# A change to a kernel

A Trainium2 kernel in Tile. Each change is traced through the code before it is run; then its result is given, and at the end why.

## The inputs

From the reference program:

~~~python
D_MODEL = 1024
BATCH = 1
SEQ = 1024
DEPTH = 1
DA_HEADS = 8
DA_HEAD_DIM = 64
DA_V_DIM = 2 * DA_HEAD_DIM
DA_QK_WIDTH = 2 * DA_HEADS * DA_HEAD_DIM
DA_WIDTH = DA_HEADS * DA_V_DIM
GLA_HEADS = 4
GLA_K_DIM = 128
GLA_V_DIM = 256
GLA_QK_WIDTH = GLA_HEADS * GLA_K_DIM
GLA_WIDTH = GLA_HEADS * GLA_V_DIM
GLA_GATE_RANK = 16
GLA_GATE_NORMALIZER = 16.0
GLA_CHUNK = 64
MIX_WIDTH = DA_WIDTH + GLA_WIDTH
Q_BLOCK = 128
NORM_EPS = 1e-6
IN_SPLITS = (DA_QK_WIDTH, DA_QK_WIDTH, DA_WIDTH, DA_WIDTH,
             GLA_QK_WIDTH, GLA_QK_WIDTH, GLA_WIDTH, GLA_WIDTH, GLA_GATE_RANK)
IN_WIDTH = sum(IN_SPLITS)
kernel_name = "hymba_diffattn_gla_sandwich"
_drawn_inputs = setup_inputs
def setup_inputs(seed: int = 0) -> dict:
    key = jax.random.key(seed)
    ks = jax.random.split(key, 14)
    f32 = jnp.float32
    L = DEPTH
    return {
        "x": jax.random.normal(ks[0], (BATCH, SEQ, D_MODEL), f32),
        "pre_norm_g": 1.0 + 0.02 * jax.random.normal(ks[1], (L, D_MODEL), f32),
        "post_norm_g": 1.0 + 0.02 * jax.random.normal(ks[2], (L, D_MODEL), f32),
        "w_in": jax.random.normal(ks[3], (L, D_MODEL, IN_WIDTH), f32) * D_MODEL ** -0.5,
        "w_gk_up": jax.random.normal(ks[4], (L, GLA_GATE_RANK, GLA_QK_WIDTH), f32) * GLA_GATE_RANK ** -0.5,
        "b_gk": 0.01 * jax.random.normal(ks[5], (L, GLA_QK_WIDTH), f32),
        "lambda_q1": 0.1 * jax.random.normal(ks[6], (L, DA_HEAD_DIM), f32),
        "lambda_k1": 0.1 * jax.random.normal(ks[7], (L, DA_HEAD_DIM), f32),
        "lambda_q2": 0.1 * jax.random.normal(ks[8], (L, DA_HEAD_DIM), f32),
        "lambda_k2": 0.1 * jax.random.normal(ks[9], (L, DA_HEAD_DIM), f32),
        "attn_subln_g": 1.0 + 0.02 * jax.random.normal(ks[10], (L, DA_V_DIM), f32),
        "gla_norm_g": 1.0 + 0.02 * jax.random.normal(ks[11], (L, GLA_V_DIM), f32),
        "w_out": jax.random.normal(ks[12], (L, MIX_WIDTH, D_MODEL), f32) * MIX_WIDTH ** -0.5,
    }
def setup_inputs(seed=0):
    import zlib
    import numpy as np
    out = dict(_drawn_inputs(seed))
    spreads = {}
    factors = {'post_norm_g': 3.944,
     'b_gk': 8.0,
     'lambda_q1': 4.685,
     'lambda_k2': 8.0,
     'attn_subln_g': 5.6,
     'gla_norm_g': 5.111}
    for name, (base, spread) in spreads.items():
        noise = np.random.default_rng([zlib.crc32(name.encode()), seed]).standard_normal(out[name].shape)
        drawn = base * np.exp(spread * noise) if base else spread * noise
        out[name] = __import__('jax').numpy.asarray(drawn.astype(out[name].dtype))
    for name, factor in factors.items():
        out[name] = (out[name] * factor).astype(out[name].dtype)
    return out
~~~

## The kernel

This version passes the check below. Parts that the changes do not touch are left out, as marked.

~~~python
from contextlib import ExitStack
import concourse.bass as bass
import concourse.tile as tile
from concourse import mybir
from concourse.masks import make_identity
from concourse._compat import with_exitstack
F32 = mybir.dt.float32
F32R = mybir.dt.float32r
AF = mybir.ActivationFunctionType
ALU = mybir.AluOpType
PSUM = bass.MemoryType.PSUM
P = 128
S = 1024
D = 1024
NT = S // P
KT = D // P
HB = 4
DA_HEADS = 8
GLA_HEADS = 4
# ... lines 20 to 22 left out
QA, KA, VA, GA, QB, KB, VB, GB, GKL = 0, 1024, 2048, 3072, 4096, 4608, 5120, 6144, 7168
# ... lines 24 to 26 left out
def hymba_kernel(
# ... lines 28 to 32 left out
    w_in: bass.AP,
# ... lines 34 to 43 left out
):
    nc = tc.nc
    act, dve, pool, pe, sp = nc.scalar, nc.vector, nc.gpsimd, nc.tensor, nc.sync
    def fp(t):
        return t.bitcast(F32)
    def cols(half):
        return slice(half * 512, half * 512 + 512)
# ... lines 51 to 57 left out
    pool.memset(fp(ones), 1.0)
# ... lines 59 to 71 left out
    qk_d = {
        n: [tc.dram_tile([2, 2, 64, S], F32, name=f"{n}{h}_d") for h in range(DA_HEADS)]
        for n in "qk"
    }
    v_d = [tc.dram_tile([2, P, NT, P], F32, name=f"v{h}_d") for h in range(DA_HEADS)]
    g_d = [tc.dram_tile([P, S], F32, name=f"g{h}_d") for h in range(DA_HEADS)]
    gq_d = [tc.dram_tile([3, P, S], F32, name=f"gq{g}_d") for g in range(GLA_HEADS)]
    gv_d = [tc.dram_tile([2, P, NT, P], F32, name=f"gv{g}_d") for g in range(GLA_HEADS)]
# ... lines 80 to 87 left out
    free = list(range(8))
    def take_bank(shape, name):
        i = free.pop(0)
        return bank(i, shape, name), i
    def mm(*a, **k):
        tc.keep_in_program_order(pe.matmul(*a, **k))
    def tr(dst, src):
        tc.keep_in_program_order(pe.transpose(dst, src, ident))
    edge = ctx.enter_context(tc.tile_pool(name="edge", bufs=1, side="right"))
    pool.memset(edge.tile([P, 120], F32, name="edge"), 0.0)
    hw = ctx.enter_context(tc.tile_pool(name="hw", bufs=1, side="right", reuse_waits="tile"))
    hpool_cm = tc.tile_pool(name="hpool", bufs=1, side="right")
    hpool = hpool_cm.__enter__()
    H = {}
    def block(n):
        if n not in H:
            pool_h, pieces = (hpool, 1) if n in ("s3", "s4") else (hw, 2)
            H[n] = [
                [
                    pool_h.tile(
                        [P, HB // pieces, 512], F32R, tag=f"{n}_{part}{i}", name=f"{n}_{part}"
                    )
                    for i in range(pieces)
                ]
                for part in ("hi", "lo")
            ]
        return H[n]
    def at(part, j):
        per = HB // len(part)
        return part[j // per][:, j % per]
    for n in ("h11", "h12"):
        block(n)
    kp = ctx.enter_context(tc.tile_pool(name="kp", bufs=1))
    ap_cm = tc.tile_pool(name="ap", bufs=1)
    ap = ap_cm.__enter__()
    def t2k(tag, bufs, name, dt=F32, shape=(P, 512)):
        return ap.tile(list(shape), dt, tag=tag, name=name, bufs=bufs)
    def t_c(name):
        return t2k("c", 4, name)
# ... lines 127 to 171 stand in the diff
        if i < 4:
            act_ins, dve_ins = normed[0]
            with tc.issue_after(act_ins.ins), tc.issue_after(dve_ins.ins):
# ... lines 175 to 240 stand in the diff
        if kind in ("QA", "KA"):
            h = n + unit
            ending = made[0] > len(order) - LEAD
            tag, bufs = ("raw", 4) if ending and order[made[0] - 1][1] == 7 else ("st", 2)
            st = ap.tile([P, 2, 512], F32R, tag=tag, name="qk_st", bufs=bufs)
            scale = -0.125 if kind == "QA" else 1.0
            act.activation(st[:, 0], c, AF.Copy, scale=scale)
            dve.scalar_tensor_tensor(st[:, 1], c, scale, fp(st[:, 0]), ALU.mult, ALU.subtract)
            d = qk_d["q" if kind == "QA" else "k"][h]
            for m in range(2):
                rows = slice(64 * m, 64 * m + 64)
# ... lines 252 to 271 stand in the diff
            act.activation(g, g, AF.Ln, bias=1.0)
            act.activation(g, g, AF.Exp, scale=-1.0)
            dve.tensor_tensor(g, c, g, ALU.mult)
            d = g_d[n + unit] if kind == "GA" else gg_d[n][unit]
            sp.dma_start(d[:, cs], g)
        elif kind == "QB":
            g = n + unit
            e_q, _ = decs[g]
            q = ap.tile([P, 2, 512], F32, tag="st", name="gq_st", bufs=2)
            dve.scalar_tensor_tensor(q[:, 0], c, QSCALE, e_q[:, cs], ALU.mult, ALU.mult)
            dve.tensor_tensor(
                q[:, 1].rearrange("p (n i) -> p n i", i=P),
                q[:, 0].rearrange("p (n i) -> p n i", i=P),
                dsteps[g][:, half * 4 : half * 4 + 4].unsqueeze(2).to_broadcast([P, 4, P]),
                ALU.mult,
            )
            sp.dma_start(gq_d[g][0:2, :, cs].rearrange("t p s -> p t s"), q)
        else:
            g = n + unit
# ... lines 291 to 302 stand in the diff
        if n in (1, 2, 4, 5):
            b[name], b["i" + name] = take_bank([P, 512], name)
# ... lines 305 to 310 stand in the diff
        if n == 1:
            snap("s1", ps)
        elif n == 2:
            done(0, 0, ps, b["s1"])
            free.append(b["iy"])
        elif n == 6:
            snap("s2", ps)
        elif n == 7:
            snap("s3", ps)
            free.append(b["ix"])
            done(1, 1, b["z"], b["s3"])
            done(1, 0, b["y"], b["s3"])
            free.append(b["iy"])
# ... lines 324 to 330 stand in the diff
        return kp.tile([P, S], F32, tag=("k0", "k1", "q0", "q1")[dec_n[0] % 4], name=name)
    xs, x2 = [], []
    def load_x(st):
        if st < 4:
            if st % 2 == 0:
                tag = ("s3_hi0", "s3_lo0")[st // 2]
                x2.append(hpool.tile([P, 2, D], F32, tag=tag, name="x2"))
            xt = x2[-1][:, st % 2, :]
        else:
            xt = t_dec("xt")
        sp.dma_start(xt, x[0, st * P : (st + 1) * P, :])
        xs.append(xt)
    def scale_x(st, cs):
        x_cs = xs[st][:, cs]
        pool.tensor_scalar(x_cs, x_cs, norms[st], 1.0, ALU.mult, ALU.mult)
    norms, normed = {}, []
    def norm_x(*sts):
        n = len(sts)
        ssq = const.tile([P, 4, n], F32, tag=f"ssq{sts[0]}", name="ssq", bufs=1)
        for i, st in enumerate(sts):
            junk = hw.tile([P, D], F32, tag=("s2_hi0", "s2_lo0")[st % 2], name="junk")
            ins = act.activation(
                junk, xs[st], AF.Square, scale=D**-0.5, accum_out=ssq[:, 0, i : i + 1]
            )
            if n == 1:
                tc.keep_in_program_order(ins)
        normed[:] = [rstd(nc, ssq[:, :, :n], eps_t, tc.keep_in_program_order if n == 1 else None)]
        for i, st in enumerate(sts):
            norms[st] = ssq[:, 1, i : i + 1]
            if n == 1:
                scale_x(st, cols(0))
            else:
                scale_x(st, slice(0, D))
    for st in range(4):
        load_x(st)
    sp.dma_start(pre_g, pre_norm_g[0].rearrange("(k p) -> p k", p=P))
    load_raw(0)
    for st in range(4, 8):
# ... lines 369 to 375 stand in the diff
    for st in range(4):
        scale_x(st, cols(1))
    def put(ps, k, dst, j):
        hi, lo = dst
        act.activation(at(hi, j), ps, AF.Copy, scale=pre_g[:, k : k + 1])
        dve.scalar_tensor_tensor(
            at(lo, j), ps, pre_g[:, k : k + 1], fp(at(hi, j)), ALU.mult, ALU.subtract
        )
    f1 = [hpool.tile([P, HB, 512], F32, tag=f"s4_{n}0", name=f"f1{n}") for n in ("hi", "lo")]
    def first(h):
        ps = [take_bank([P, 512], "xT") for _ in range(HB)]
        for i in range(4):
            for j in range(HB):
                k = h * HB + j
                tr(ps[j][0][:, i * P : (i + 1) * P], xs[i][:, k * P : (k + 1) * P])
        hi, lo = H[("h11", "h12")[h]]
        for j in range(HB):
            put(ps[j][0], h * HB + j, (hi, lo), j)
            if h:
                act.activation(f1[h][:, j], ps[j][0], AF.Copy, scale=pre_g[:, h * HB + j : h * HB + j + 1])
            else:
                pool.tensor_tensor(f1[h][:, j], fp(at(hi, j)), fp(at(lo, j)), ALU.add)
            free.append(ps[j][1])
    def parts(n, j, f):
        hi, lo = block(n)
        act.copy(at(hi, j), f)
        dve.tensor_tensor(at(lo, j), f, fp(at(hi, j)), ALU.subtract)
    def blocks(j):
        pss = []
        for k in (j, j + HB):
            ps, i = take_bank([P, 512], "xT")
            for n in range(4):
                tr(ps[:, n * P : (n + 1) * P], xs[4 + n][:, k * P : (k + 1) * P])
            pss.append(ps)
            free.append(i)
        k = j + HB
        h21 = t_c("h21")
        act.activation(h21, pss[0], AF.Copy, scale=pre_g[:, j : j + 1])
        put(pss[1], k, block("h22"), j)
        s1 = t_c("s1")
        dve.scalar_tensor_tensor(s1, pss[1], pre_g[:, k : k + 1], h21, ALU.mult, ALU.add)
        parts("s1", j, s1)
        h11 = f1[0][:, j]
        dve.tensor_tensor(h21, h11, h21, ALU.subtract)
        dve.tensor_tensor(h11, s1, h11, ALU.subtract)
        parts("s2", j, h11)
        parts("s3", j, h21)
    made = [0]
# ... lines 424 to 426 left out
    def wo_step(n):
        if n in (1, 5) and wo_open:
            e, dh, raw = wo_open.pop()
            hi = t2k("c", 4, "wo_hi", F32R)
            act.copy(hi, raw)
            lo = raw.bitcast(F32R)
            dve.tensor_tensor(lo, raw, fp(hi), ALU.subtract)
            for t, src in enumerate((hi, lo)):
                sp.dma_start(wod[e][t][:, cols(dh)], fp(src))
        if n in (1, 6) and wo_todo:
            e, dh = wo_todo.pop(0)
            raw = ap.tile([P, 512], F32, tag="t4", name="wo_raw", bufs=1)
            sp.dma_start(raw, w_out[0, e * P : (e + 1) * P, cols(dh)])
            wo_open.append((e, dh, raw))
    def go(n):
        for _ in range(n):
            i = made[0]
            if i == len(order):
                return
            made[0] = i + 1
            for a in range(4):
                prepare(i + a)
            step(i)
            if order[i][0] > EARLY:
                wo_step(order[i][1])
            if fill and next(fill[0], 0) == 0:
                fill.pop(0)
    prepare(0)
# ... lines 455 to 465 stand in the diff
    go(3)
    s4 = [kp.tile([P, 2, 512], F32, tag=f"k{i}", name="s4") for i in range(2)]
    for j in range(HB):
        dve.tensor_tensor(s4[j // 2][:, j % 2], f1[1][:, j], f1[0][:, j], ALU.subtract)
    for j in range(HB):
        parts("s4", j, s4[j // 2][:, j % 2])
    gkl = kp.tile([P, S], F32R, tag="ks0", name="gkl")
    ku = kp.tile([P, 2, 512], F32R, tag="ks1", name="ku")
    up, keep = ku[:, 0], fp(ku)[:, 1]
    def low_rank():
        R = GK_RANK
        pool.memset(keep, 1.0)
        pool.memset(keep.rearrange("p (c i) -> p c i", i=64)[:, :, 0:1], 0.0)
        gk_up = t_c("gk_up")[:R]
        sp.dma_start(gk_up, w_gk_up[0])
        wl2 = kp.tile([P, KT + HB, 64], F32R, tag="q0", name="wl2")
        wd = t_c("wd").rearrange("p (k r) -> p k r", r=R)
        wd, wl = wd[:, KT : KT + HB], wd[:, :KT]
        sp.dma_start(wl, w_in[0, :, GKL : GKL + GK_RANK].rearrange("(k p) c -> p k c", p=P))
        pool.memset(fp(wl2), 0.0)
        dve.tensor_tensor(wd, wl[:, HB:], wl[:, :HB], ALU.subtract)
        for dst, src in ((wl2[:, :KT], wl), (wl2[:, KT:], wd)):
            dve.tensor_copy(dst[:, :, :R], src)
            dve.tensor_tensor(dst[:, :, 32 : 32 + R], src, fp(dst[:, :, :R]), ALU.subtract)
        pool.memset(fp(gkl), 0.0)
        pool.memset(fp(up), 0.0)
        dve.tensor_copy(up[0:R], gk_up)
        dve.tensor_copy(up[32 : 32 + R], gk_up)
        dve.tensor_tensor(up[64 : 64 + R], gk_up, fp(up[0:R]), ALU.subtract)
        dve.tensor_tensor(up[96 : 96 + R], gk_up, fp(up[0:R]), ALU.subtract)
        go(2)
        for half in range(2):
            cs = cols(half)
            ps, i = take_bank([P, 512], "gkl_ps")
            terms = ((0, "h11"), (HB, "h12")) if half == 0 else ((0, "s1"), (KT, "h22"))
            for part in range(2):
                for o, n in terms:
                    for k in range(HB):
                        mm(
                            ps[:64], wl2[:, o + k, :], at(H[n][part], k),
                            start=(part == 0 and o == 0 and k == 0),
                            stop=(part == 1 and o != 0 and k == HB - 1),
                        )
            free.append(i)
            low = t_c("low")[:R]
            act.copy(low, ps[32 : 32 + R])
            dve.tensor_tensor(low, low, ps[:R], ALU.add)
            dve.tensor_copy(gkl[0:R, cs], low)
            dve.tensor_copy(gkl[64 : 64 + R, cs], low)
            dve.tensor_tensor(gkl[32 : 32 + R, cs], low, fp(gkl[0:R, cs]), ALU.subtract)
            dve.tensor_tensor(gkl[96 : 96 + R, cs], low, fp(gkl[0:R, cs]), ALU.subtract)
            go(1)
    def decay(g):
        b, t = t_dec("b"), t_dec("t")
        for half in range(2):
            cs = cols(half)
            ps, i = take_bank([P, 512], "gk")
            mm(ps, up[:, g * P : (g + 1) * P], gkl[:, cs], start=True, stop=True)
            act.activation(t[:, cs], ps, AF.Abs, bias=bgk[:, g : g + 1])
            dve.tensor_scalar(b[:, cs], ps, bgk[:, g : g + 1], 0.0, ALU.add, ALU.min)
            free.append(i)
        act.activation(t, t, AF.Exp, scale=-1.0)
        act.activation(t, t, AF.Ln, bias=1.0)
        dve.tensor_tensor(t, b, t, ALU.subtract)
        for half in range(2):
            cs = cols(half)
            dve.tensor_tensor_scan(b[:, cs], keep, t[:, cs], 0.0, ALU.mult, ALU.add)
        b4 = b.rearrange("p (n c i) -> p n c i", c=2, i=64)
        dstep = dsteps[g]
        last = const.tile([P, NT, 2], F32, tag="last", name="last", bufs=2)
        dve.tensor_copy(last, b4[:, :, :, 63])
        dve.tensor_tensor(
            b4[:, :, 0, :], b4[:, :, 0, :],
            last[:, :, 0:1].to_broadcast([P, NT, 64]), ALU.subtract,
        )
        dve.tensor_copy(dstep[:, 0:1], last[:, 0, 0:1])
        dve.tensor_tensor(dstep[:, 1:], last[:, 1:, 0], last[:, :-1, 1], ALU.add)
        act.activation(dstep, dstep, AF.Exp, scale=1.0 / 16)
# ... lines 544 to 550 stand in the diff
    decay(0)
    go(3)
    decay(1)
    sp.dma_start(sub_g, attn_subln_g[0].rearrange("(p o) -> p o", o=1))
    dve.tensor_scalar(sub_g, sub_g, 1.0 - LAM_INIT, None, ALU.mult)
    sp.dma_start(gla_g, gla_norm_g[0].rearrange("(t p) -> p t", p=P))
    lam4 = t_c("lam4").rearrange("p (a b) -> p a b", b=128)[:, :, :64]
    for i, src in enumerate((lambda_q1, lambda_k1, lambda_q2, lambda_k2)):
        sp.dma_start(lam4[:, i, :], src[0:1, :].to_broadcast([P, 64]))
    for i in range(2):
        dve.tensor_tensor(lam4[:, 2 * i, :], lam4[:, 2 * i, :], lam4[:, 2 * i + 1, :], ALU.mult)
        dve.tensor_reduce(lams[:, i : i + 1], lam4[:, 2 * i, :], mybir.AxisListType.X, ALU.add)
    act.activation(lams, lams, AF.Exp)
    dve.tensor_tensor(lam, lams[:, 0:1], lams[:, 1:2], ALU.subtract)
    dve.tensor_scalar(lam, lam, LAM_INIT, None, ALU.add)
    go(order.index((7, 2)) - made[0])
    go(2)
    decay(2)
    go(3)
    decay(3)
    def mean_square(os, tile):
        sq = tile("sq")
        act.activation(sq, os[0], AF.Square)
        for o in os[1:]:
            sq2 = tile("sq")
            act.activation(sq2, o, AF.Square)
            dve.tensor_tensor(sq, sq, sq2, ALU.add)
        return sq
    loaded = {}
    def gla_loads(g, half):
        if g < GLA_HEADS and (g, half) not in loaded:
            cs = cols(half)
            kq = kp.tile([P, 2, 512], F32, tag="q0", name="kq")
            v = kp.tile([P, 2, 4, P], F32, tag="k0", name="gv")
            qd = kp.tile([P, 512], F32, tag="q1", name="gqd")
            sp.dma_start(kq[:, 0], gq_d[g][2, :, cs])
            sp.dma_start(kq[:, 1], gq_d[g][0, :, cs])
            for t in range(2):
                sp.dma_start(v[:, t], gv_d[g][t, :, half * 4 : half * 4 + 4, :])
            sp.dma_start(qd, gq_d[g][1, :, cs])
            loaded[g, half] = kq, v, qd
        return loaded.get((g, half))
    def gla(g):
        u = None
        for half in range(2):
            cs = cols(half)
            kq, v, qd = gla_loads(g, half)
            gates = kp.tile([P, 2, 512], F32, tag="ks1", name="gg")
            yield
            o = kp.tile([P, 2, 512], F32, tag="ks0", name="go")
            an = kp.tile([P, 2, 4, P], F32, tag="k1", name="gan")
            a, kn = an[:, 0], an[:, 1]
            pa, ib = take_bank([P, 4, P], "pa")
            for i in range(4):
                c = slice(i * P, i * P + P)
                mm(pa[:, i, :], kq[:, 0, c], kq[:, 1, c], start=True, stop=True)
            free.append(ib)
            act.copy(a, pa)
# ... lines 609 to 612 left out
            pk, ib = take_bank([P, 4, P], "pk")
            for i in range(4):
                tr(pk[:, i, :], kq[:, 0, i * P : i * P + P])
            free.append(ib)
            act.copy(kn, pk)
# ... lines 618 to 620 left out
            for m in range(2):
                us = [u]
                kv, ib = take_bank([P, 2, 256], "kv")
                n = half * 4 + 2 * m
                for i in range(min(2, NT - 1 - n)):
                    for t in range(2):
                        mm(
# ... lines 628 to 630 left out
                for i in range(min(2, NT - 1 - n)):
# ... lines 632 to 634 left out
                    else:
                        dve.scalar_tensor_tensor(
                            u, u1, dsteps[g][:, n + i : n + i + 1], kv[:, i], ALU.mult, ALU.add
                        )
                    us.append(u)
                free.append(ib)
                yield
                po, ib = take_bank([P, 2, 256], "gpo")
                for i in range(2):
                    c = slice((2 * m + i) * P, (2 * m + i + 1) * P)
                    for t in range(2):
                        oc = po[:, t, i * P : (i + 1) * P]
                        mm(
# ... lines 648 to 650 left out
                        if us[i] is not None:
                            mm(oc, us[i][:, t * P : (t + 1) * P], qd[:, c], start=False, stop=True)
                act.copy(o[:, :, m * 256 : m * 256 + 256], po)
                free.append(ib)
                yield
            gla_loads(*((g, 1) if half == 0 else (g + 1, 0)))
            sq = mean_square([o[:, 0], o[:, 1]], t_c)
            hl = kp.tile([P, 2, 512], F32R, tag="k1", name="sq_hl")
            act.copy(hl[:, 0], sq)
            dve.tensor_tensor(hl[:, 1], sq, fp(hl[:, 0]), ALU.subtract)
# ... lines 661 to 663 left out
            ms, ib = take_bank([P, 512], "gms")
            for i in range(2):
                mm(ms, ones, hl[:, i], start=(i == 0), stop=(i == 1))
            r = t_c("r")
            act.activation(r, ms, AF.Ln, bias=eps_t, scale=1.0 / 256)
            free.append(ib)
            act.activation(r, r, AF.Exp, scale=-0.5)
            m_hi = gates.bitcast(F32R)
            for t in range(2):
# ... lines 673 to 676 left out
                act.copy(m_hi[:, t], o[:, t])
                m_lo = o[:, t].bitcast(F32R)
                dve.tensor_tensor(m_lo, o[:, t], fp(m_hi[:, t]), ALU.subtract)
                for i, src in enumerate((m_hi[:, t], m_lo)):
                    sp.dma_start(
                        mixe[half * 4 : half * 4 + 4, i, :, 2 * g + t, :].rearrange("s p c -> p s c"),
                        fp(src).rearrange("p (s c) -> p s c", c=P),
                    )
            yield
    def chain(*streams):
        for st in streams:
            yield from st
    def load_qk(h, n, half):
        if h % 2 and half == 0 and n != "q":
            t = smps[0].tile([P, 2, 512], F32R, tag=f"{n}0", name=f"{n}0")
        else:
            t = kp.tile([P, 2, 512], F32R, tag=f"{n}{half}", name=f"{n}{half}")
        for m in range(2):
            d = qk_d["q" if n == "q" else "k"][h][m, :, :, cols(half)]
            if n != "ks":
                sp.dma_start(fp(t[:, m]), d.rearrange("t p s -> (t p) s"))
            else:
                for i in range(2):
                    sp.dma_start(fp(t[64 * i : 64 * i + 64, m]), d[1 - i])
        qk[h, n, half] = t
    qk, smps = {}, []
    go(order.index((11, 5)) - made[0])
    fill.append(chain(*(gla(g) for g in range(GLA_HEADS))))
    go(len(order) - made[0] - LEAD)
    for _ in fill[0] if fill else ():
        pass
    fill.clear()
    for n in ("q", "k", "ks"):
        load_qk(0, n, 1)
        if n != "q":
            load_qk(0, n, 0)
    load_qk(0, "q", 0)
    E, wo = D // P, {}
    md = mixd.rearrange("(e p) s -> p e s", p=P)
    def weights(e):
        i = e % 8
        wo[e] = [
            hw.tile(
                [P, D], F32R, tag=f"{('h11', 'h12', 's1', 'h22')[i // 2]}_{n}{i % 2}", name=f"wo_{n}"
            )
            for n in ("hi", "lo")
        ]
        for t in range(2):
            ins = sp.dma_start(fp(wo[e][t]), wod[e][t])
# ... lines 726 to 728 left out
    def mix_tiles():
        n_mix[0] += 1
        return [
            hw.tile([P, 8, P], F32R, tag=f"s2_{n}{n_mix[0] % 2}", name=f"m_{n}")
            for n in ("hi", "lo")
        ]
    def mix(st):
        part = mix_tiles()
        for t in range(2):
            ins = sp.dma_start(fp(part[t]), mixe[st, t])
            if st < 2:
                tc.keep_in_program_order(ins)
        return part
    for e in range(E, E + 4):
        weights(e)
    go(2)
    mix0 = mix(0)
    go(3)
    weights(E + 4)
# ... lines 748 to 755 stand in the diff
    assert len(order_b) == 8
    SC, TR, PO, Y = order_b[:3], order_b[3:5], order_b[5], order_b[6:]
    def merge(*streams):
        now = [st[0] for st in streams]
        live = [iter(st[3]) for st in streams]
        until = [None] * len(streams)
        while any(live):
            ready = [i for i, it in enumerate(live) if it and (until[i] is None or until[i]())]
            i = min(ready, key=lambda i: now[i])
            now[i] = max(now[i], min(now[k] for k in ready))
            c = next(live[i], None)
            until[i] = None
            if c is None:
                live[i] = None
            elif callable(c):
                until[i] = c
            else:
                begin, end, cost, _ = streams[i]
# ... lines 774 to 776 left out
    smps.append(smp)
    pp = ctx.enter_context(tc.tile_pool(name="pp", bufs=1, side="right", reuse_waits="tile"))
# ... lines 779 to 781 left out
    def load_v(h):
        v = [smp.tile([P, NT, P], F32R, tag=f"v{t}", name=f"v{t}", bufs=2) for t in range(2)]
        for t in range(2):
            sp.dma_start(fp(v[t]), v_d[h][t])
# ... lines 786 to 794 left out
    def scores(h, qb):
        n = (qb + 1) * P
        qc = slice(qb % 4 * P, qb % 4 * P + P)
        st = const.tile([P, 6], F32, tag="stt", name="stt", bufs=4)
        p0 = pp.tile([P, n], F32, tag=f"p0_{qb}", name="p0", bufs=1)
        p1 = smp.tile([P, S], F32, tag="p1", name="p1", bufs=2)
        for m, p in enumerate((p0, p1)):
            q = qk[h, "q", qb // 4][:, m, qc]
            parts = parts_of(n)
            for i, (a, b) in enumerate(parts):
                sc = sc_bank("sc", [P, 512])
                for j, name in enumerate(("k", "ks")):
                    for half in range(2):
                        lo, hi = max(a, half * 512), min(b, half * 512 + 512)
                        if lo < hi:
                            mm(
                                sc[:, lo - a : hi - a], q,
                                qk[h, name, half][:, m, lo - half * 512 : hi - half * 512],
# ... lines 813 to 816 left out
                dve.tensor_tensor_reduce(
                    p[:, a:e], sc[:, : e - a],
                    maskt[:, NZ + P - (e - a) :] if last else maskt[:, : e - a],
                    1.0, 3e38 if i == 0 else st[:, 4 + m : 5 + m], ALU.add, ALU.min,
# ... lines 821 to 828 left out
                if last and m:
                    dve.reciprocal(st[:, 4:6], st[:, 2:4])
                    pool.tensor_scalar(
                        p1[:, :n], p1[:, :n], st[:, 5:6], lam, ALU.mult, ALU.mult
                    )
                    dve.scalar_tensor_tensor(
                        p0[:, :n], p0[:, :n], st[:, 4:5], p1[:, :n], ALU.mult, ALU.subtract
                    )
                    w[h, qb] = p0
                    c += 0.25 + n / 1024 * 1.4
                yield c
    def all_scores():
        for h in range(DA_HEADS):
            for qb in range(NT - 1, -1, -1):
# ... lines 843 to 845 left out
                if qb == 4 and h + 1 < DA_HEADS:
                    for n in ("q", "k", "ks"):
                        load_qk(h + 1, n, 1)
                    for n in ("k", "ks"):
                        load_qk(h + 1, n, 0)
            if h + 1 < DA_HEADS:
                load_qk(h + 1, "q", 0)
        scored.append(True)
    def values(h, j, v, o):
        yield lambda: (h, 2 * j) in w
        po = bank(PO, [P, 256], "po")
        def turn(g):
            n = 512 if g < j else 384
            pt = tr_bank("wtr", [P, 512])
            for c in range(0, n, P):
                t, i = (c // 256, c % 256 // P) if c < 256 or g < j else (1, 1)
                kt = 2 * g + t
                tr(pt[:, c : c + P], w[h, 2 * j + i][:, kt * P : (kt + 1) * P])
            hi = smp.tile([P, 512], F32R, tag="wt_hi", name="wt_hi", bufs=3)
            lo = smp.tile([P, 512], F32R, tag="wt_lo", name="wt_lo", bufs=3)
            act.copy(hi[:, :n], pt[:, :n])
            dve.tensor_tensor(lo[:, :n], pt[:, :n], fp(hi[:, :n]), ALU.subtract)
            return hi, lo
        def times(g, wt):
            hi, lo = wt
            for t in range(2):
# ... lines 872 to 874 left out
                for i, (a, b) in enumerate(((v[0], hi), (v[1], hi), (v[0], lo))):
                    mm(
                        po[:, 256 - ns :], a[:, kt, :], b[:, 256 * t : 256 * t + ns],
                        start=(kt == 0 and i == 0), stop=(kt >= 2 * j and i == 2),
                        skip_group_check=end,
                    )
        ready = []
        for g in range(j + 1):
            ready.append((g, turn(g)))
            if g == j:
                used.add((h, j))
            yield 0.5
            if len(ready) > 1:
                times(*ready.pop(0))
# ... lines 889 to 891 left out
        times(*ready.pop(0))
        act.copy(o[:, j % 2 * 256 : j % 2 * 256 + 256], po)
        yield 0.5
    def attn_norm(h, half, o):
        if h < DA_HEADS - 1:
            gate = smp.tile([P, 512], F32, tag="gate", name="gate", bufs=2)
        else:
            gate = kp.tile([P, 512], F32, tag=("q1", "k1")[half], name="gate")
# ... lines 900 to 903 left out
        act.copy(hl[:, 0], sq)
        dve.tensor_tensor(hl[:, 1], sq, fp(hl[:, 0]), ALU.subtract)
# ... lines 906 to 909 left out
        for i in range(2):
            mm(ms, ones, hl[:, i], start=(i == 0), stop=(i == 1))
# ... lines 912 to 916 left out
        if h < DA_HEADS - 1:
            sp.dma_start(mixd[h * P : (h + 1) * P, cols(half)], gate)
            stored.append(h)
# ... lines 920 to 922 left out
    def mingle(a, b):
        a, b = iter(a), iter(b)
        for c in a:
            yield c
            if callable(c):
                continue
# ... lines 929 to 932 left out
    def all_values():
        carry = iter(())
        nxt = load_v(0)
        for h in range(DA_HEADS):
            v = nxt
            o = [smp.tile([P, 512], F32, tag="o", name="o", bufs=3) for _ in range(2)]
            yield from mingle(values(h, 3, v, o[1]), carry)
            if h + 1 < DA_HEADS:
# ... lines 941 to 954 left out
    def load_mix(st, e, n, pool_d=None):
        rows = slice(st * P, (st + 1) * P)
# ... lines 957 to 960 left out
        sp.dma_start(raw[:, :n, :], md[:, e : e + n, rows])
        return raw
    def mix_part(st, e, n, raw=None, pool_d=None):
        raw = load_mix(st, e, n, pool_d) if raw is None else raw
        if pool_d:
            hi, lo = (
                pool_d.tile([P, 4, P], F32R, tag=f"m_{p}", name=f"m_{p}", bufs=4) for p in ("hi", "lo")
            )
        else:
            hi, lo = mix_tiles()
        pin(pool_d, act.copy(hi[:, :n, :], raw[:, :n, :]))
        dve.tensor_tensor(lo[:, :n, :], raw[:, :n, :], fp(hi[:, :n, :]), ALU.subtract)
        return hi, lo
    def last_part(st, part):
        src = last_mix[st // 4][:, st % 4 * P : st % 4 * P + P]
        hi, lo = part
        pin(True, act.copy(hi[:, 3, :], src))
        dve.tensor_tensor(lo[:, 3, :], src, fp(hi[:, 3, :]), ALU.subtract)
    def times(ps, part, e0, dh, e, last):
        mh, ml = part
        hi, lo = wo[e]
        for i, (a, b) in enumerate(((mh, hi), (ml, hi), (mh, lo))):
            mm(
# ... lines 984 to 988 left out
    def y_tile(ps):
        y = smp.tile([P, 512], F32, tag="yst", name="yst", bufs=2)
        act.copy(y, ps)
        return y
    def out_early():
        part = mix0
        ps = [y_bank(0, dh, "ypart") for dh in range(2)]
# ... lines 996 to 1006 left out
        for st in range(1, NT - 1):
            part, nxt = nxt, mix(st + 1)
            rows = slice(ENDS[st - 1] * P, ENDS[st - 1] * P + P)
            sp.dma_start(out[0, rows, :], x[0, rows, :])
# ... lines 1011 to 1018 left out
        ps = [y_bank(NT - 1, dh, "ypart") for dh in range(2)]
        raws_o = [load_mix(st, 0, 4) for st in range(3)]
        for e in range(E, E + 8):
# ... lines 1022 to 1025 left out
            if e == E + 6:
                nxt = mix_part(0, 0, 4, raws_o.pop(0))
        for dh in range(2):
            sp.dma_start(yd[NT - 1][dh], y_tile(ps[dh]))
        for st in range(NT):
            part = nxt
            if st + 3 < NT:
                raws_o.append(load_mix(st + 3, 0, 4))
            if st + 1 < NT:
                nxt = mix_part(st + 1, 0, 4, raws_o.pop(0))
            for dh in range(2):
# ... lines 1037 to 1040 left out
                pool.dma_start(yd[st][dh], y_tile(ps), accum_op=ALU.add)
        yield lambda: len(stored) >= 2 * (DA_HEADS - 1) - 1
        mix_pair(0)
        for n, st in enumerate(ENDS[:2]):
# ... lines 1045 to 1051 left out
        for st in ENDS[:2]:
# ... lines 1053 to 1061 left out
    def mix_pair(n):
        hi, lo = (t.rearrange("p (a b) c -> p a b c", b=4) for t in mix_tiles())
        for i, st in enumerate(ENDS[n : n + 2]):
            raw = load_mix(st, 4, 3)
            act.copy(hi[:, i, :3], raw[:, :3])
            dve.tensor_tensor(lo[:, i, :3], raw[:, :3], fp(hi[:, i, :3]), ALU.subtract)
            parts_d[st] = hi[:, i], lo[:, i]
# ... lines 1069 to 1071 left out
        for st in ENDS[:2]:
# ... lines 1073 to 1078 left out
    LAST, ENDS = 2, [4, 5, 6, 7, 0, 1, 2, 3]
    def open_bank(b):
        if b not in opened:
            opened[b] = bank(b, [P, 512], "yps")
            mm(opened[b], ones, wo[4][0][:, :512], start=True, stop=True)
    def seed(st, dh, b, yp):
        open_bank(b)
        ps = ps_d[st, dh] = opened.pop(b, None) or bank(b, [P, 512], "yps")
        opened[b] = None
        pin(b not in Y, act.copy(ps, yp))
    def last_times(st, dh, part, e):
        mh, ml = part
        hi, lo = wo[e]
        for i, (a, b) in enumerate(((mh, hi), (ml, hi), (mh, lo))):
            mm(
                ps_d[st, dh], a[:, e - 4, :], b[:, cols(dh)],
                start=False, stop=(e == 7 and i == 2), skip_group_check=True,
# ... lines 1096 to 1102 left out
    merge(
        [0.0, T, DA_HEADS * s_cost, all_scores()],
        [LAG, T + LAG, DA_HEADS * 10.5, all_values()],
# ... lines 1106 to 1113 left out
    def fetch(n):
        if n >= NT:
            return
        st = ENDS[n]
        if n > 3:
            raws_d[n] = load_mix(st, 4, 3, fin)
        if n > 1:
            yps[n] = [fin.tile([P, 512], F32, name="yp", bufs=6) for _ in range(2)]
# ... lines 1122 to 1129 left out
        st = ENDS[n]
# ... lines 1131 to 1135 left out
    def finish(n):
        st = ENDS[n]
        rows = slice(st * P, (st + 1) * P)
# ... lines 1139 to 1149 left out
        total = dve.tensor_tensor(ssq[:, 0], ssq[:, 2], ssq[:, 3], ALU.add)
# ... lines 1151 to 1154 left out
        for dh in range(2):
            cs = cols(dh)
            if n < NT - LAST:
# ... lines 1158 to 1160 left out
                pool.dma_start(out[0, rows, cs], y[:, cs], accum_op=ALU.add)
            else:
                dve.scalar_tensor_tensor(
                    y[:, cs], y[:, cs], ssq[:, 1], xts[n][:, cs], ALU.mult, ALU.add
                )
                sp.dma_start(out[0, rows, cs], y[:, cs])
# ... lines 1167 to 1172 left out
def rstd(nc, t, eps_t, pin=None):
# ... lines 1174 to 1177 left out
    pin(nc.vector.scalar_tensor_tensor(t[:, 2], t[:, 0], EPS, t[:, 2], ALU.add, ALU.mult))
    pin(nc.vector.tensor_scalar(t[:, 2], t[:, 2], -0.5, 1.5, ALU.mult, ALU.add))
    return exp, pin(nc.vector.tensor_tensor(t[:, 1], t[:, 1], t[:, 2], ALU.mult))
_INS = [
    "x", "pre_norm_g", "post_norm_g", "w_in", "w_gk_up", "b_gk", "lambda_q1", "lambda_k1",
# ... lines 1183 to 1186 left out
def kernel(**inputs):
# ... lines 1188 to 1194 left out
    for name in _INS:
        a = _np.ascontiguousarray(inputs[name])
        arrays[f"in_{name}_dram"] = a
        args.append(nc.dram_tensor(f"in_{name}_dram", a.shape, _mybir.dt.from_np(a.dtype), kind="ExternalInput").ap())
    for i, (shape, dtype) in enumerate(_OUTS):
        dt = _mybir.dt.from_np(_np.dtype(dtype))
        args.append(nc.dram_tensor(f"out_{i}_dram", shape, dt, kind="ExternalOutput").ap())
# ... lines 1202 to 1206 left out
~~~

## The check

Each version is built for the chip and then run in the instruction-level simulator with its race detector on. The run must end, and the outputs must be finite and agree with the reference within bounds. A version can fail by a data race, a semaphore race, a deadlock, NaN or inf, wrong values, a read of memory that it has not written, or a refusal by the build. The simulator fills memory that was never written with NaN and refuses most reads of bytes that still belong to an earlier tile. Tile gives a tile its slot at its first write; tiles of one tag take their slots in the order in which the code first writes them, while other ready work may be reordered; a deadlock over slots is found when the kernel is built.

## Change 1, to the kernel above

~~~diff
--- before.py
+++ after.py
@@ -127,45 +127,61 @@
     def t_st(name, dt=F32):
         return t2k("st", 4, name, dt)
     pairs = [("VB", g, VB + 256 * g) for g in range(4)]
-    pairs += [("VA", 0, VA), ("QB", 0, QB), ("KB", 0, KB), ("GB", 0, GB), ("GB", 1, GB + 256)]
+    pairs += [("KA", 0, KA), ("QB", 0, QB), ("KB", 0, KB), ("GB", 0, GB), ("GB", 1, GB + 256)]
     pairs += [("QB", 2, QB + 256), ("KB", 2, KB + 256), ("GB", 2, GB + 512), ("GB", 3, GB + 768)]
-    for h in range(0, DA_HEADS, 2):
-        if h == DA_HEADS - 2:
-            pairs += [("GA", g, GA + g * P) for g in range(0, DA_HEADS, 2)]
-        pairs += [("VA", h, VA + h * P)] * (h > 0)
-        pairs += [("KA", h, KA + h * P), ("QA", h, QA + h * P)]
+    pairs += [("QA", 0, QA)]
+    for h in (0, 4):
+        pairs += [("VA", h, VA + h * P), ("VA", h + 2, VA + h * P + 256)]
+        pairs += [(n, h + 2, c + h * P + 256) for n, c in (("KA", KA), ("QA", QA)) if not h]
+        pairs += [(n, 4, c + 512) for n, c in (("KA", KA), ("QA", QA)) if h]
+    pairs += [("GA", g, GA + g * P) for g in range(0, DA_HEADS, 2)]
+    pairs += [("KA", 6, KA + 768), ("QA", 6, QA + 768)]
+    def wide(p):
+        return pairs[p][0] in ("VA", "VB")
     raws = {}
-    def load_raw(p):
-        if p < len(pairs) and p not in raws:
-            c0 = pairs[p][2]
-            raws[p] = []
-            for kh in range(2):
+    def load_raw(p, halves=(0, 1)):
+        if p >= len(pairs):
+            return
+        c0 = pairs[p][2]
+        for kh in halves:
+            if kh not in raws.setdefault(p, {}):
                 r = ap.tile([P, HB, 256], F32, tag="raw", name="w_raw", bufs=4)
                 rows = slice(kh * 512, kh * 512 + 512)
                 sp.dma_start(r, w_in[0, rows, c0 : c0 + 256].rearrange("(k p) c -> p k c", p=P))
-                raws[p].append(r)
+                raws[p][kh] = r
     EARLY = 5
-    order = [(0, 1), (0, 2), (1, 1), (1, 2), (2, 1), (3, 1), (2, 2), (3, 2), (4, 1), (4, 2)]
+    order = [(0, 1), (1, 1), (0, 2), (1, 2), (2, 1), (3, 1), (2, 2), (3, 2), (4, 1), (4, 2)]
     n_early = len(order)
     y, z = len(pairs) - 2, len(pairs) - 1
+    groups = []
     for p in range(y):
+        if wide(p) and p % 2:
+            groups[-1].append(p)
+        else:
+            groups.append([p])
+    for prev, group in zip([[]] + groups, groups):
         for n in (1, 2, 5, 6, 4, 7):
-            if (p, n) in order[:n_early]:
-                continue
-            order.append((p, n))
-            if p and n == (5 if p < EARLY else 1):
-                order.append((p - 1, 3))
+            if (group[0], n) not in order[:n_early]:
+                order += [(p, n) for p in group]
+            if n == (5 if group[0] < EARLY else 1):
+                order += [(p, 3) for p in prev]
+    i = order.index((1, 4))
+    order[i : i + 2] = order[i + 1], order[i]
     order += [(y, 1), (y - 1, 3), (y, 2), (y, 5), (z, 1), (z, 2), (z, 5), (y, 6), (z, 6), (y, 4)]
     order += [(y, 7), (z, 4), (z, 7), (y, 3), (z, 3)]
     LEAD = 8
-    ts, ws, early = {}, {}, {}
+    ws, ws_wide, early = {}, {}, {}
     def load_early(p):
         c0 = pairs[p][2]
-        r = kp.tile([P, 2, HB, P], F32, tag=f"ks{p % 2}", name="w_early")
-        for kh in range(2):
+        if wide(p):
+            early[p] = [kp.tile([P, HB, 256], F32, tag=f"ks{i}", name="w_early") for i in range(2)]
+        else:
+            r = kp.tile([P, 2, HB, P], F32, tag="ks0", name="w_early")
+            early[p] = [r[:, 0], r[:, 1]]
+        for kh, r in enumerate(early[p]):
             rows = slice(kh * 512, kh * 512 + 512)
-            sp.dma_start(r[:, kh], w_in[0, rows, c0 : c0 + P].rearrange("(k p) c -> p k c", p=P))
-        early[p] = r
+            n = 256 if wide(p) else P
+            sp.dma_start(r, w_in[0, rows, c0 : c0 + n].rearrange("(k p) c -> p k c", p=P))
     def prepare(i):
         if i >= len(order) or i in ws:
             return
@@ -175,66 +191,92 @@
                 make_weights(i)
         else:
             make_weights(i)
-    def make_weights(i):
-        p, n = order[i]
-        if p in early and n < 3:
-            src = early[p][:, n - 1]
-        else:
+    def fetch_raw(p, n, i):
+        if not wide(p):
             load_raw(p)
             if i >= n_early:
                 load_raw(p + 1)
-            top, bot = raws[p]
-            b11, b12 = top[:, :, :P], top[:, :, P:]
-            b21, b22 = bot[:, :, :P], bot[:, :, P:]
-            def t(tag, n_bufs, a, b):
-                r = ap.tile([P, HB, P], F32, tag=tag, name=tag, bufs=n_bufs)
-                dve.tensor_tensor(r, a, b, ALU.subtract)
-                return r
+        elif p >= 4 or p == 0:
+            load_raw(p)
+            if p and n == 1:
+                load_raw(p + 1)
+            if n == 4:
+                load_raw(p + 2, (0,))
+                if p == 0:
+                    load_raw(3, (0,))
+            elif n == 7:
+                if p == 0:
+                    load_raw(3, (1,))
+                else:
+                    load_raw(p + 2, (1,))
+        else:
             if n == 5:
-                src = ts[p] = t("t1", 2, b12, b11)
+                load_raw(2, (1,))
+            elif n == 4:
+                load_raw(4, (0,))
+            elif n == 7:
+                load_raw(4, (1,))
+    def make_weights(i):
+        p, n = order[i]
+        if wide(p) and p % 2:
+            ws[i] = ws_wide[p - 1, n]
+            return
+        if p in early and n < 3:
+            src = early[p][n - 1]
+        else:
+            fetch_raw(p, n, i)
+            if wide(p):
+                (b11, b21), (b12, b22) = ([raws[q].get(kh) for kh in range(2)] for q in (p, p + 1))
+            else:
+                top, bot = raws[p][0], raws[p][1]
+                b11, b12 = top[:, :, :P], top[:, :, P:]
+                b21, b22 = bot[:, :, :P], bot[:, :, P:]
+            def sub(dst, a, b):
+                dve.tensor_tensor(dst, a, b, ALU.subtract)
+                return dst
+            if n == 5:
+                src = sub(b11, b12, b11)
             elif n == 6:
-                src = ts[p]
-                dve.tensor_tensor(src, b22, src, ALU.subtract)
+                src = sub(b11, b22, b11)
             elif n == 4:
-                src = ts.pop(p)
-                dve.tensor_tensor(src, b21, src, ALU.subtract)
+                src = sub(b21, b21, b11)
             elif n == 7:
-                src = t("t3", 1, b22, b12)
+                src = sub(b12, b22, b12)
             else:
                 src = {1: b11, 2: b21, 3: b22}[n]
-        w = ap.tile([P, 2, HB, P], F32R, tag="ring", name="w", bufs=NRING)
-        act.copy(w[:, 0], src)
-        dve.tensor_tensor(w[:, 1], src, fp(w[:, 0]), ALU.subtract)
+        if wide(p):
+            w = [ap.tile([P, HB, 256], F32R, tag="ring", name="w", bufs=NRING) for _ in range(2)]
+            ws_wide[p, n] = w
+        else:
+            w2 = ap.tile([P, 2, HB, P], F32R, tag="ring", name="w", bufs=NRING)
+            w = [w2[:, 0], w2[:, 1]]
+        act.copy(w[0], src)
+        dve.tensor_tensor(w[1], src, fp(w[0]), ALU.subtract)
         ws[i] = w
     LEFT = {1: "h11", 2: "h12", 3: "s4", 4: "h22", 5: "s1", 6: "s2", 7: "s3"}
     NRING = 5
     def multiply(i, ps, start):
-        hi, lo = H[LEFT[order[i][1]]]
+        p, n = order[i]
+        hi, lo = H[LEFT[n]]
         w = ws.pop(i)
-        for j, (a, b) in enumerate(((0, hi), (1, hi), (0, lo))):
-            for k in range(HB):
-                mm(
-                    ps, w[:, a, k, :], at(b, k),
-                    start=(start and j == 0 and k == 0), stop=(j == 2 and k == HB - 1),
-                    skip_group_check=not start,
-                )
-    later = []
-    def after(steps, fn):
-        later.append([steps, fn])
-    def tick():
-        for item in list(later):
-            item[0] -= 1
-            if item[0] <= 0:
-                later.remove(item)
-                item[1]()
-    def turned(c, sink):
-        def go():
-            pt, i = take_bank([P, 4, P], "vtr")
-            for j in range(4):
-                tr(pt[:, j, :], c[:, j * P : (j + 1) * P])
-            sink(pt)
-            free.append(i)
-        after(3 if made[0] < 16 else 2, go)
+        if not wide(p):
+            for j, (a, b) in enumerate(((0, hi), (1, hi), (0, lo))):
+                for k in range(HB):
+                    mm(
+                        ps, w[a][:, k, :], at(b, k),
+                        start=(start and j == 0 and k == 0), stop=(j == 2 and k == HB - 1),
+                        skip_group_check=not start,
+                    )
+            return
+        for t in range(2):
+            c = slice((p % 2 * 2 + t) * P, (p % 2 * 2 + t + 1) * P)
+            for j, (a, b) in enumerate(((0, hi), (1, hi), (0, lo))):
+                for k in range(HB):
+                    mm(
+                        ps[:, t * 256 : t * 256 + 256], at(b, k)[:, c], w[a][:, k, :],
+                        start=(start and j == 0 and k == 0), stop=(j == 2 and k == HB - 1),
+                        skip_group_check=not start,
+                    )
     decs = {}
     def take(kind, n, half, unit, c):
         cs = cols(half)
@@ -252,20 +294,6 @@
                 ins = sp.dma_start(d[m, :, :, cs].rearrange("t p s -> p t s"), fp(st[rows]))
                 if ending:
                     tc.keep_in_program_order(ins)
-        elif kind == "VA":
-            def sink(pt):
-                st = ap.tile([P, 2, 4, P], F32R, tag="st", name="v_st", bufs=2)
-                act.copy(st[:, 0], pt)
-                dve.tensor_tensor(st[:, 1], pt, fp(st[:, 0]), ALU.subtract)
-                for t in range(2):
-                    sp.dma_start(v_d[n + unit][t, :, half * 4 : half * 4 + 4, :], fp(st[:, t]))
-            turned(c, sink)
-        elif kind == "VB":
-            def sink(pt):
-                st = ap.tile([P, 4, P], F32, tag="st", name="gv_st", bufs=2)
-                act.copy(st, pt)
-                sp.dma_start(gv_d[n][unit, :, half * 4 : half * 4 + 4, :], st)
-            turned(c, sink)
         elif kind in ("GA", "GB"):
             g = ap.tile([P, 512], F32, tag="st", name="g_st", bufs=2)
             act.activation(g, c, AF.Exp, scale=-1.0)
@@ -291,12 +319,31 @@
             k = ap.tile([P, 512], F32, tag="st", name="gk_st", bufs=2)
             dve.tensor_tensor(k, c, decs[g][1][:, cs], ALU.mult)
             sp.dma_start(gq_d[g][2, :, cs], k)
+    def take_values(p, half, unit, p0, p1):
+        kind, n, _ = pairs[p - p % 2]
+        tiles = slice(half * 4 + p % 2 * 2, half * 4 + p % 2 * 2 + 2)
+        p0, p1 = (t.rearrange("p (n u c) -> p u n c", u=2, c=P) for t in (p0, p1))
+        if kind == "VB":
+            st = ap.tile([P, 2, 2, P], F32, tag="st", name="gv_st", bufs=2)
+            dve.tensor_tensor(st, p0, p1, ALU.add)
+            for u in range(2):
+                sp.dma_start(gv_d[n + unit][u, :, tiles, :], st[:, u])
+        else:
+            c = t_c("c").rearrange("p (u n c) -> p u n c", u=2, c=P)
+            dve.tensor_tensor(c, p0, p1, ALU.add)
+            st = ap.tile([P, 2, 2, 2, P], F32R, tag="st", name="v_st", bufs=2)
+            act.copy(st[:, 0], c)
+            dve.tensor_tensor(st[:, 1], c, fp(st[:, 0]), ALU.subtract)
+            for u in range(2):
+                for t in range(2):
+                    sp.dma_start(v_d[n + 2 * unit + u][t, :, tiles, :], fp(st[:, t, u]))
     sums = {}
     def step(i):
         p, n = order[i]
         kind, m, _ = pairs[p]
         def snap(k, ps):
-            b[k] = t_c("s") if k == "s3" and p >= len(pairs) - 2 else t2k("s", 2, "s")
+            other = k == "s3" and (wide(p) or p >= len(pairs) - 2)
+            b[k] = t_c("s") if other else t2k("s", 4, "s")
             act.copy(b[k], ps)
         b = sums.setdefault(p, {})
         name = {1: "x", 2: "y", 5: "z", 6: "x", 4: "y", 7: "x", 3: "z"}[n]
@@ -305,6 +352,8 @@
         ps = b[name]
         multiply(i, ps, n not in (6, 7, 3))
         def done(half, unit, p0, p1):
+            if wide(p):
+                return take_values(p, half, unit, p0, p1)
             c = t_c("c")
             dve.tensor_tensor(c, p0, p1, ALU.add)
             take(kind, m, half, unit, c)
@@ -324,7 +373,6 @@
         elif n == 3:
             done(0, 1, ps, b["s2"])
             free.append(b["iz"])
-        tick()
     dec_n = [0]
     def t_dec(name):
         dec_n[0] += 1
@@ -369,7 +417,6 @@
         load_x(st)
     load_raw(1)
     load_early(2)
-    load_early(3)
     load_early(4)
     for st in range(4):
         norm_x(st)
@@ -455,11 +502,11 @@
     first(0)
     for i in range(1, 4):
         prepare(i)
-    go(1)
+    go(2)
     first(1)
     norm_x(4, 5)
     norm_x(6, 7)
-    go(2)
+    go(1)
     for j in range(HB):
         blocks(j)
         go(1)
@@ -544,7 +591,7 @@
         act.activation(t, b, AF.Exp, scale=-1.0 / 16)
         act.activation(b, b, AF.Exp, scale=1.0 / 16)
         decs[g] = b, t
-    go(2)
+    go(6)
     sp.dma_start(bgk, b_gk[0].rearrange("(t p) -> p t", p=P))
     low_rank()
     go(3)
@@ -748,8 +795,6 @@
     go(2)
     weights(E + 5)
     go(1)
-    for _ in range(4):
-        tick()
     ap_cm.__exit__(None, None, None)
     hpool_cm.__exit__(None, None, None)
     order_b = list(free)
~~~

### Trace

1. The diff, in order.
- Pair list: VB 0 to 3 at indices 0..3, KA0 at 4, QA0 at 13, VA at 14, 15, 18 and 19. `wide(p)` marks VA and VB.
- `load_raw` takes halves; tag `raw`, 4 slots.
- `order` is grouped and has one swap at `(1, 4)`.
- `load_early` uses tags `ks0` and `ks1`.
- `fetch_raw` is new. `make_weights` works in place on raw tiles, so tags `t1` and `t3` go. Wide weights take two `ring` slots.
- `multiply` gets a wide branch writing a [P, 512] bank as two 256-column halves.
- `turned`, `after` and `tick` go, with the `vtr` banks.
- `take_values` is new: tag `st`, dram `gv_d` and `v_d`. Tag `s` goes from 2 to 4 slots.
- `load_early(3)` goes; the `go` counts change.

2. Groups. The wide pairs give [0,1], [2,3], [14,15], [18,19]; y=26, z=27. After the ten early entries come (0,5),(1,5),(0,6),(1,6),(0,4),(0,7),(1,4),(1,7),(2,5),(3,5),(0,3),(1,3). The swap puts (0,7) before (1,4).

3. Does `free.pop(0)` ever meet an empty list? `go(2)` holds x0 and x1, and `first(1)` takes four more: 6. By the tenth step x0..x4 are held: 5. z0 and z1 make 7, y0 makes 8, and (0,7) returns x0 and y0: 6. Then y1 makes 7, and (1,7) leaves 5. In `low_rank` z2 and z3 are added, at most 7, and `gkl_ps` finds a free bank both times. At `decay(1)`, x2,x3,x4,z2,z3,y2,y3 are held and one bank is free, which both halves use in turn, each reading it before the next take. The list does not run out; the swap is what keeps it at 8.

4. Are raw tiles read before they are loaded or after they change? At (0,5) `sub(b11, b12, b11)` overwrites b11, whose plain value only n=1 needed. (0,6) makes b22-(b12-b11), (0,4) makes b21 minus that, and (0,7) overwrites b12; (0,3) reads b22 unchanged. The loads of 2t and 3t at (0,4) wait for 0t and 0b, 3b waits for 1t, and 2b waits for 1b, which (0,3) releases before (2,4) needs 2b. 4t and 4b follow at (2,4) and (2,7). Each blocked load waits on DVE or ACT reads that need only earlier loads, so no cycle is seen.

5. Ring: at (1,6) the prepared entries are W6, W4 and W7, six tiles for five slots. The sixth waits for a W6 tile, freed by matmuls of (1,6), which do not depend on W7. It closes. `ks0`: early[4] waits for early[2][0], read at (2,1), well before (4,1).

6. Layout of the wide product: `at(b, k)[:, c]` is 128 tokens stationary and `w[a][:, k, :]` is 256 columns moving, so the output is [tokens, 256] at `t * 256`. The rearrange `(n u c)` reads n as the token tile and u as the 128-column block. `tiles` = half*4 + p%2*2 onward agrees with c. `gv_d[n + unit][u]` gives heads 0 and 1 for pairs 0 and 1; `v_d[n + 2 * unit + u]` gives heads 0..3 for 14 and 15. Every add has one PSUM input (ps, y or z) and one SBUF snap, which is legal on the Vector engine. `v_st` is 1024 words, 4 KiB, the same as the largest other `st` tiles.

7. Space: `s` grows by 2 × 2 KiB, while `t1` (2 × 2 KiB) and `t3` (2 KiB) go. No growth.

8. Snaps: s2 of 0 and 1 stay in `s` until (0,3) and (1,3); s2 of 2 and 3 come after that. Around (14,1) there are s2 of 13 and two s1 tiles: 3 of 4. It closes.

9. Accumulation in the bank: `for t in range(2)` with `start=(start and j == 0 and k == 0)`. With start true, as at (0,1), t=0 issues one start matmul on columns 0..255 and eleven without it, then t=1 issues another start matmul on columns 256..511 of the same bank, with 128 output partitions each time. Does the second start touch the first half? The Trainium skill's page on PSUM says a matmul with `first_mm` clears the written bits, not the data, over the whole 2 KiB bank on the quadrants it writes. The bank is [P, 512] fp32, exactly 2 KiB, so after t=1's start the bits of columns 0..255 are clear, their data intact. Within the step nothing more is written to those columns, and `snap("s1", ps)` copies the right data.

10. Is the bank continued later? `multiply(i, ps, n not in (6, 7, 3))`: (0,6) goes on in x0 with start False everywhere. Its first matmul on columns 0..255 finds clear bits and overwrites, setting them; the other eleven add. Columns 256..511 have their bits set and add properly. So x0 holds P6 alone in columns 0..255, and P1+P6 in columns 256..511. No DVE or ACT write can restore the bits, and x0 was held since (0,1), so no other matmul rewrites that bank.

11. Consequence: `snap("s2", ps)` carries the loss of P1 for t=0, and `done(0, 1, ps, b["s2"])` uses it. (0,7) goes on in the same x0 bank; the bits were set by (0,6), so it adds, but to the truncated sum: s3 also lacks P1. At (0,3), z0, started at (0,5) by the same two starts, loses P5 on columns 0..255. Thus the blocks (1,0), (1,1) and (0,1) of token tiles with t=0 are wrong by whole products; only (0,0) is right. The narrow branch has one start per bank and is not affected.

12. Could the group check stop it? The continuing matmuls pass `skip_group_check=not start`, hence True, and the t=0 group has its stop before the t=1 start. Nothing printed refuses it. All data is finite, and PE order makes the result the same on every run, with no race.

13. Weighing: banks, raw slots, ring slots, layouts and space close. The second start in each wide x and z bank clears bits that (p,6) and (p,3) rely on, on every schedule. V of both attention and GLA would be wrong by order-one amounts in half of the token tiles of three of the four blocks, far above any bound. The forecast is finite but wrong outputs; the remaining doubt is a slot interaction in left-out lines.

Verdict before the run: it gives wrong values (chance of passing: 8 in 100).

### Result

The version deadlocked.

~~~text
DeadlockException: Deadlock detected!
Tile wo_hi_6248 (needed by I-6250, InstDMACopy from kernel.py::772) is waiting for a slot of tag 'h11_hi0' of pool 'hw' (bufs=1); all of that tag's slots are held by h11_hi_177.
Tile wo_lo_6249 (needed by I-6251, InstDMACopy from kernel.py::772) is waiting for a slot of tag 'h11_lo0' of pool 'hw' (bufs=1); all of that tag's slots are held by h11_lo_179.
Tile wo_hi_6252 (needed by I-6254, InstDMACopy from kernel.py::772) is waiting for a slot of tag 'h11_hi1' of pool 'hw' (bufs=1); all of that tag's slots are held by h11_hi_178.
Tile wo_lo_6253 (needed by I-6255, InstDMACopy from kernel.py::772) is waiting for a slot of tag 'h11_lo1' of pool 'hw' (bufs=1); all of that tag's slots are held by h11_lo_180.
Tile wo_hi_6256 (needed by I-6258, InstDMACopy from kernel.py::772) is waiting for a slot of tag 'h12_hi0' of pool 'hw' (bufs=1); all of that tag's slots are held by h12_hi_181.
Tile wo_lo_6257 (needed by I-6259, InstDMACopy from kernel.py::772) is waiting for a slot of tag 'h12_lo0' of pool 'hw' (bufs=1); all of that tag's slots are held by h12_lo_183.
Tile wo_hi_6260 (needed by I-6262, InstDMACopy from kernel.py::772) is waiting for a slot of tag 'h12_hi1' of pool 'hw' (bufs=1); all of that tag's slots are held by h12_hi_182.
Tile wo_lo_6261 (needed by I-6263, InstDMACopy from kernel.py::772) is waiting for a slot of tag 'h12_lo1' of pool 'hw' (bufs=1); all of that tag's slots are held by h12_lo_184.
Tile gg_3922 (needed by I-3984, InstDMACopy from kernel.py::666) is waiting for a slot of tag 'ks1' of pool 'kp' (bufs=1); all of that tag's slots are held by gg_3461.
Tile wo_raw_3611 (needed by I-3612, InstDMACopy from kernel.py::486) is waiting for a slot of tag 't4' of pool 'ap' (bufs=1); all of that tag's slots are held by wo_raw_3567.
Tile gv_4140 (needed by I-4144, InstDMACopy from kernel.py::636) is waiting for a slot of tag 'k0' of pool 'kp' (bufs=1); all of that tag's slots are held by gv_3746.
[cut]
~~~

## Trying a fix

The message (cut at its end) shows `wo_raw_3611` waiting for the only `t4` slot, held by `wo_raw_3567`. `wo_step` loads at n 1 and 6 but pops at 1 and 5. The change's `order += [(p, n) for p in group]` makes (14,6),(15,6) adjacent, likely these tiles: two loads, no pop between. `wo_open.pop()` then takes the newer raw. Its `wo_hi` precedes the older one's in tag `c`, yet needs `t4`, which only the older one's later use frees: a cycle. The `hw`, `ks1` and `k0` waits likely follow. One repair is to keep at most one raw open; testing `wo_open` at the load also covers (18,6),(19,6) and (y,6),(z,6). Steps 9 to 11 found a second fault in the same paired steps; one start per bank mends it.

~~~diff
--- before.py
+++ after.py
@@ -275,6 +275,6 @@
                     mm(
                         ps[:, t * 256 : t * 256 + 256], at(b, k)[:, c], w[a][:, k, :],
-                        start=(start and j == 0 and k == 0), stop=(j == 2 and k == HB - 1),
-                        skip_group_check=not start,
+                        start=(start and t == 0 and j == 0 and k == 0), stop=(j == 2 and k == HB - 1),
+                        skip_group_check=not start or t > 0,
                     )
     decs = {}
@@ -481,5 +481,5 @@
             for t, src in enumerate((hi, lo)):
                 sp.dma_start(wod[e][t][:, cols(dh)], fp(src))
-        if n in (1, 6) and wo_todo:
+        if n in (1, 6) and wo_todo and not wo_open:
             e, dh = wo_todo.pop(0)
             raw = ap.tile([P, 512], F32, tag="t4", name="wo_raw", bufs=1)
~~~

A second raw is no longer requested before the first is popped, so `t4` cannot block tag `c`. Skipped loads move to later steps; the left-out list likely still empties before the end. The single start clears the bank, so the second half's first product overwrites and both halves keep their bits. Those matmuls open no group of their own, hence the flag the continuing ones already carry. The remaining risk is a further slot cycle behind the cut message. Chance of passing: 70 in 100.

The patched version passed the check.

The run confirms that the cycle is gone and the values agree; the version was not run on a chip. The guard cures the cycle by postponing a load, as at (15,6) and, if `wo_todo` still holds an entry there, at (19,6); with one `t4` slot that load could not have started before the open raw's last use anyway. No run had the load guard without the start hunk, so the second fault remains argued, not proven. The start hunk's wider `skip_group_check` drops the group check on all twelve matmuls of the second half in a step that starts a bank.

## Why change 1 failed

The deciding rules are the code's one `t4` slot and its pop of the newest entry, with the stated rule that tiles of one tag are first written in code order. Before the change, wherever `wo_step` ran, n=4, n=7 and the next pair's n=1, which pops, followed each n=6. The closing (y,6), (z,6) were the exception, presumably reached after `wo_todo` was empty; its contents are not printed.

On a chip. The build stops while the instructions are being ordered, so no program exists and nothing reaches a chip.

The trace in hindsight. No step visited `wo_step`. Step 2 named the groups, [14,15] among them, but wrote out the order only around the first pairs, and step 13 put the remaining doubt in "a slot interaction in left-out lines"; that is the wrong place, because `go`, `wo_step`, `bufs=1` and the pop are printed. The contents of `wo_todo` are left out. Step 12's "Nothing printed refuses it" holds for the matmul flags alone: with entries left in `wo_todo`, the printed `wo_step` makes the build refuse the version. Running `wo_step` over (14,6), (15,6), (16,1) would have shown two opens with no close between.

Steps 9 to 11 rest on the Trainium skill's rule that a starting matmul clears the written bits over the whole bank in the quadrants it writes, and the printed lines did issue two starts. The forecast of wrong values was never reached, since the build stopped first. The patched version has one start per wide bank and passes, which agrees with that reading.

To carry over. When a change reorders steps, replay every helper that branches on the step kind, here open and close of a one-slot tile, over the new order. With a LIFO list over a one-slot tag, a second open before a close makes the newer load close first, and the older load that holds the slot can then be stuck behind it.
